# A change to a kernel

A Trainium2 kernel in raw Bass. Each change is traced through the code before it is run; then its result is given, and at the end why.

## The inputs

From the reference program:

~~~python
D_MODEL = 1024
BATCH = 1
SEQ = 256
DEPTH = 2
MEM_LEN = 256
ROPE_THETA = 500000.0
ROPE_FRAC = 4
LN_EPS = 1e-5
NEG_INF = -1e30
DEEPNORM_ALPHA = (2 * DEPTH) ** 0.25
DEEPNORM_BETA = (8 * DEPTH) ** -0.25
A_HEADS = 4
A_QK_DIM = D_MODEL // 32
A_V_DIM = 2 * A_QK_DIM
A_QBLK = 128
B_HEADS = 6
B_HEAD_DIM = D_MODEL // 16
B_GROUPS = ((128, 1), (512, 4), (2048, 16))
C_HEADS = 4
C_K_DIM = 3 * D_MODEL // 64
C_V_DIM = 3 * D_MODEL // 32
C_GATE_RANK = 16
C_GATE_TAU = 16.0
C_CHUNK = 16
IN_SPLITS = (
    A_HEADS * 2 * A_QK_DIM, A_HEADS * 2 * A_QK_DIM, A_HEADS * A_V_DIM,
    B_HEADS * B_HEAD_DIM, B_HEADS * B_HEAD_DIM, B_HEADS * B_HEAD_DIM,
    C_HEADS * C_K_DIM, C_HEADS * C_K_DIM, C_HEADS * C_V_DIM, C_HEADS * C_V_DIM,
    C_GATE_RANK,
)
IN_BOUNDS = tuple(int(c) for c in np.cumsum((0,) + IN_SPLITS))
IN_COLS = IN_BOUNDS[-1]
VALUE_SLOTS = (2, 5, 8)
XA_HEADS = 4
XA_HEAD_DIM = D_MODEL // XA_HEADS
N_EXPERTS = 8
TOP_K = 2
F_MOE = 7 * D_MODEL // 2
~~~

The reference program's inputs, by name, type and shape:

~~~text
x: float32 [1, 256, 1024]
mem: float32 [1, 256, 1024]
positions: int32 [1, 256]
w_in: float32 [2, 1024, 3088]
lam_q1: float32 [2, 32]
lam_k1: float32 [2, 32]
lam_q2: float32 [2, 32]
lam_k2: float32 [2, 32]
diff_norm_g: float32 [2, 64]
gla_wa2: float32 [2, 16, 192]
gla_ba: float32 [2, 192]
gla_norm_g: float32 [2, 96]
w_out: float32 [2, 1024, 1024]
ln_mix_g: float32 [2, 1024]
ln_mix_b: float32 [2, 1024]
xa_wq: float32 [2, 1024, 1024]
xa_wkv: float32 [2, 1024, 2048]
xa_wo: float32 [2, 1024, 1024]
ln_xa_g: float32 [2, 1024]
ln_xa_b: float32 [2, 1024]
ffd_w13: float32 [1, 1024, 5632]
ffd_w2: float32 [1, 2816, 1024]
moe_router: float32 [1, 1024, 8]
moe_w13: float32 [1, 8, 1024, 7168]
moe_w2: float32 [1, 8, 3584, 1024]
ln_ffn_g: float32 [2, 1024]
ln_ffn_b: float32 [2, 1024]
~~~

## The kernel

This version passes the check below. Parts that the changes do not touch are left out, as marked.

~~~python
import math
from contextlib import ExitStack
import numpy as np
import concourse.bass as bass
from concourse import mybir
F32 = mybir.dt.float32
I32 = mybir.dt.int32
F32R = mybir.dt.float32r
ALU = mybir.AluOpType
ACT = mybir.ActivationFunctionType
AX = mybir.AxisListType.X
P = 128
D = 1024
S = 256
T = S // P
KC = D // P
N = 512
DEPTH = 2
ALPHA = (2 * DEPTH) ** 0.25
EPS = 1e-5
# ... lines 21 to 32 left out
NE, F_MOE = 8, 3584
EXTRA = 3
ROPE = 8
RAW_SLOTS = 7
DENSE_SLOTS = 5
SPLIT_SLOTS = 3
RAW_ORDER = (6, 4, 0, 1, 2, 5, 3)
# ... lines 40 to 46 left out
DENSE_HALVES = [(l, n, g) for l in range(DEPTH) for n in range(L1 if l == 0 else MIX_PANELS)
# ... lines 48 to 80 left out
               for i, name in enumerate(SPLIT_HALVES)}
MOE_PAIRS = F_MOE // N
ITEM_HALVES = 6 * MOE_PAIRS
UNITS = 7
# ... lines 85 to 92 stand in the diff
LEVELS = 7
GSTEPS = LEVELS + 2
MAGIC = 1.5 * 2.0 ** 23
PI2 = (6.28125, 0.0019350051879882812, 3.0198e-07)
def shape_constants():
    i = np.arange(P)
    q = np.arange(S).reshape(T, P).T
    k = np.arange(S)
# ... lines 101 to 114 left out
    freq = (THETA ** (-np.arange(0, 2 * ROPE, 2, dtype=np.float32) / np.float32(2 * ROPE))).astype(np.float32)
# ... lines 116 to 119 left out
    zeros = np.zeros((P, D), np.float32)
    return {"zeros": zeros, "mask_a": mask_a, "mask_b": mask_b, "level": level, "square": square,
            "rows": np.ascontiguousarray(rows)}
def bass_decoder(nc, a, out):
    ctx = ExitStack()
    with ctx:
        def sb(name, shape, dt=F32):
# ... lines 127 to 132 stand in the diff
        ringf = ring[:, :, :].rearrange("p s n -> p (s n)")
        x = sb("x", [P, T, D])
        ln_gb = sb("ln_gb", [P, 2, D])
        square = sb("square", [P, 4, P])
        ident, before, ones, place = (square[:, n, :] for n in range(4))
        rows = sb("rows", [P, ROPE + NE + NE * NE])
        freq = rows[:, 0:ROPE]
        eid = rows[:, ROPE:ROPE + NE]
        earlier = rows[:, ROPE + NE:].rearrange("p (e f) -> p e f", e=NE)
        w_router = sb("w_router", [P, KC, NE])
        ln_cols = sb("ln_cols", [P, 2, KC])
        router_gb = sb("router_gb", [P, KC, 2 * NE])
        logit_gb = sb("logit_gb", [P, 2 * NE])
        stats = sb("stats", [P, T, 2, 6])
        mv = sb("mv", [P, T, 2])
# ... lines 148 to 154 stand in the diff
        row = sb("row", [P, T, NE])
        row_of = sb("row_of", [P, 2, T])
        row_i = sb("row_i", [P, 2, T], I32)
        row_step = sb("row_step", [P, 2, NE])
        kept = sb("kept", [P, 2, T])
        kept_w = sb("kept_w", [P, 2, T])
# ... lines 161 to 164 left out
        gates = sb("gates", [P, T, 12])
        slot = sb("slot", [P, T, 12])
# ... lines 167 to 170 left out
        with ExitStack() as scope:
# ... lines 172 to 179 left out
            accum = sbe("accum", [P, T, D])
            acc = accum[:, :, :]
            base = sbe("base", [P, D])[:, :]
            other = sbe("other", [P, D])[:, :]
# ... lines 184 to 186 left out
            back = sbe("back", [P, T, P])
            facts = sbe("facts", [P, T, 4])
            slot_facts = sbe("slot_facts", [P, 4])
            slot_i = sbe("slot_i", [P, 2], I32)
        with ExitStack() as scope:
            def twin(name, shape):
                return scope.enter_context(nc.sbuf_tensor(name, shape, F32R))
            late_r = twin("late_r", [P, 4 * KC * N])[:, :]
# ... lines 195 to 200 stand in the diff
        xT = sb("xT", [P, KC, S])
        tr = late[:, 0:4096].rearrange("p (b s) -> p b s", b=16)
        kT = late[:, 4096:6144].rearrange("p (c s) -> p c s", c=KC)
        v_mem = late[:, 6144:8192].rearrange("p (t d) -> p t d", t=T)
# ... lines 205 to 210 left out
        xa_lo = [late_r[:, c0:c0 + D].rearrange("p (c s) -> p c s", c=KC) for c0 in (11264, 4096)]
# ... lines 212 to 215 left out
        memT = sb("memT", [P, KC, S])
        centred = memT[:, 0:D // S, :].rearrange("p c s -> p (c s)")
        h = sb("h", [P, T, IN_COLS])
        hflat = h[:, :, :].rearrange("p t n -> p (t n)")
        h_hi = h_r[:, :, :].rearrange("p t n -> p (t n)")[:, 0:F_DENSE // P * S].rearrange("p (c s) -> p c s", s=S)
# ... lines 221 to 226 stand in the diff
        st = spare[:, 0:8 * P].rearrange("p (h b s) -> p h b s", b=4, h=2)
        stx = spare[:, 8 * P:12 * P].rearrange("p (b h s) -> p b h s", b=2, h=2)
        high = {"spare": ring_r[:, RAW_SLOTS - 1, :], "ring": ring_r[:, DENSE_SLOTS, :], "o_tok": late_r[:, 8192:10240], "dec_late": late_r[:, 12288:14336],
                "qk": qk_r[:, :, :, :].rearrange("p m n s -> p (m n s)"), "tr": late_r[:, 2048:4096],
                "dec_early": late_r[:, 10240:12288], "keys": late_r[:, 4096:6144], "v_mem": late_r[:, 6144:8192],
                "probs": late_r[:, 14336:16384], "xT": xT_r[:, :, :].rearrange("p c s -> p (c s)")}
        high_split = {"h_qk": h_r[:, :, A_Q:B_VAL].rearrange("p t (s n) -> p s t n", s=2)[:, :, :, 0:N],
                      "h_gate": h_r[:, :, 2 * D:3 * D].rearrange("p t (s n) -> p s t n", s=2)}
        pT = qk[:, 0, :, :].rearrange("p n s -> p (n s)").rearrange("p (c s) -> p c s", c=8)
        memT_lo = sb("memT_lo", [P, KC, S], F32R)[:, :, :]
        mask_a = sb("mask_a", [P, T, S])
        mask_b = sb("mask_b", [P, T, S])
        level = sb("level", [P, LEVELS, P // 2], I32)
        lamv = sb("lamv", [P, DEPTH, 4, AQ])
        g_a = sb("g_a", [P, DEPTH, AV])
        g_c = sb("g_c", [P, DEPTH, CV])
        ba = sb("ba", [P, DEPTH, CH * CK])
        wa2 = sb("wa2", [CR, DEPTH, CH * CK])
# ... lines 245 to 251 stand in the diff
        wr_split = sb("wr_split", [P, 2, KC, CR], F32R)
        wr_hi, wr_lo = (wr_split[:, m, :, :] for m in range(2))
        rankT = late[0:CR, 2048:2048 + S]
        decay_sum = sb("decay_sum", [P, 2, T, P])
# ... lines 256 to 268 left out
        ln_in = sem("ln_in")
# ... lines 270 to 308 left out
        var_ready, rstd_ready = sem("var_ready"), sem("rstd_ready")
        ln_done = sem("ln_done")
# ... lines 311 to 322 left out
        sel_ready, back_ready = sem("sel_ready"), sem("back_ready")
# ... lines 324 to 327 left out
        facts_psum, facts_taken, slots_moved = sem("facts_psum"), sem("facts_taken"), sem("slots_moved")
# ... lines 329 to 332 left out
        mean_ready = sem("mean_ready")
        vstep = sem("vstep")
        sstep = sem("sstep")
        pstep = sem("pstep")
        CONSTS = 13
        POWERS = 3 + 3 * T
        KV_ACT = 8
        TURN = {"x0": 0, "mem": 1}
        for l in range(DEPTH):
# ... lines 342 to 392 left out
        def logit_bank(t):
            return 2 * (acc_use(DEPTH - 1, MIX_PANELS - O_P) % 2) + 1 if t else 4
        def wait_used(engine, index):
            l, n, g = DENSE_HALVES[index]
            if n == L1 - 1:
                engine.wait_ge(w2_ready, T)
            elif g == 0 or n >= L1 - W2_P:
                own = sum(1 for m, k, c in DENSE_HALVES[:index + 1] if (c == 0 or k >= L1 - W2_P) and k != L1 - 1)
# ... lines 401 to 408 left out
        def cross_bank(t, i):
            return ps[:, 4 + 2 * t + i // 2, i % 2 * S:(i % 2 + 1) * S]
        sent = nc.dram_tensor("sent_rows", (NE + EXTRA + 1, P, D), F32).ap()
# ... lines 412 to 414 left out
        def _(sp):
# ... lines 416 to 424 left out
            def load_constants():
                for dst, src in (
                    (square[:, 1:4, :], a["square"][:, 1:4, :]),
                    (mask_a[:, :, :], a["mask_a"]), (mask_b[:, :, :], a["mask_b"]), (level[:, :, :], a["level"]),
                    (lamv[:, :, 0, :], a["lam_q1"].unsqueeze(0).to_broadcast([P, DEPTH, AQ])),
                    (lamv[:, :, 1, :], a["lam_k1"].unsqueeze(0).to_broadcast([P, DEPTH, AQ])),
                    (lamv[:, :, 2, :], a["lam_q2"].unsqueeze(0).to_broadcast([P, DEPTH, AQ])),
                    (lamv[:, :, 3, :], a["lam_k2"].unsqueeze(0).to_broadcast([P, DEPTH, AQ])),
                    (g_a[:, :, :], a["diff_norm_g"].unsqueeze(0).to_broadcast([P, DEPTH, AV])),
                    (g_c[:, :, :], a["gla_norm_g"].unsqueeze(0).to_broadcast([P, DEPTH, CV])),
                    (ba[:, :, :], a["gla_ba"].unsqueeze(0).to_broadcast([P, DEPTH, CH * CK])),
# ... lines 436 to 442 left out
            def clear_rows(part):
                each = (NE + EXTRA + 1) // KV_P
                for n in range(each * part, each * (part + 1)):
# ... lines 446 to 448 left out
            def load_ln(k):
                l, s = divmod(k, 3)
                g, b = (("ln_mix_g", "ln_mix_b"), ("ln_xa_g", "ln_xa_b"), ("ln_ffn_g", "ln_ffn_b"))[s]
                if k:
                    sp.wait_ge(ln_done, T * k)
                for n, w in enumerate((g, b)):
                    sp.dma_start(ln_gb[:, n, :], a[w][l:l + 1, :].to_broadcast([P, D])).then_inc(ln_in, 16)
# ... lines 456 to 466 left out
            for l in range(DEPTH):
                for n in range(L1 if l == 0 else MIX_PANELS):
# ... lines 469 to 473 left out
                    if l == DEPTH - 1 and IN_P <= n < IN_P + KV_P:
# ... lines 475 to 479 left out
                    if l == 0 and n == MIX_PANELS - 1:
                        for m, w in enumerate(("ln_xa_g", "ln_xa_b")):
                            sp.dma_start(ln_cols[:, m, :], a[w][DEPTH - 1].rearrange("(c p) -> p c", p=P),
# ... lines 483 to 485 left out
            def item_half(q, i, e):
# ... lines 487 to 493 left out
                slot = ring[:, RAW_ORDER[q % RAW_SLOTS], :].rearrange("p (c n) -> p c n", c=4 if q < 4 * MOE_PAIRS else 2)
                sp.dma_start(slot, src).then_inc(raw_in[q % RAW_SLOTS], 16)
# ... lines 496 to 510 left out
            for q, slot in enumerate(RAW_ORDER):
                if slot < DENSE_SLOTS:
                    wait_used(sp, max(i for i in range(len(DENSE_HALVES)) if i % DENSE_SLOTS == slot))
                elif slot == DENSE_SLOTS:
                    wait_used(sp, max(HALF_AT[name] for name in SPLIT_HALVES if HIGH_HOME[name] == "ring"))
                else:
                    sp.wait_ge(gla_out, T * DEPTH)
# ... lines 518 to 523 left out
            with sp.If(n_items > NE):
                with sp.Fori(NE, n_items) as i:
                    e = sp.value_load(table_i[0:1, bass.ds(i - (NE - 1), 1)], min_val=0, max_val=NE - 1)
                    item_halves(i, e)
            for t in range(T):
                sp.wait_ge(ln_done, T * 5 + t + 1)
                sp.dma_start(out[0, 0:S].rearrange("(t p) d -> p t d", p=P)[:, t, :], acc[:, t, :]).then_inc(out_done, 16)
            sp.wait_ge(out_done, 16 * T)
            sp.wait_ge(slots_moved, 32)
        @block.gpsimd
        def _(pool):
            pool.memset(above[:, 0, :, :, :], 1.0).then_inc(warm_set, 1)
            pool.memset(mhalf[:, :], -0.5).then_inc(pstep, 1)
            pool.memset(cpad[:, :, :, CK:64], 0.0).then_inc(pstep, 1)
            pool.wait_ge(pstep, 2)
            def clear(parity):
                pool.memset(qk[:, parity, 1, :], 0.0).then_inc(zeros_ready, 1)
            def power(k, c):
                pool.wait_ge(var_ready, k + 1)
                pool.tensor_tensor(rstd[:, c], var[:, c], mhalf[:, c], ALU.pow).then_inc(rstd_ready, 1)
            def send_rows():
                pool.wait_ge(rows_in, CLEARED)
                pool.wait_ge(rows_stored, 16)
                pool.wait_ge(ln_done, T * (3 * DEPTH - 1))
                pool.wait_ge(rows_known, 1)
                for t in range(T):
                    for c in range(2):
                        pool.wait_ge(lo_ready, SENT_AT[2 * t + c])
                        pool.indirect_dma_start(sent.rearrange("e p d -> (e p) d"),
                                                bass.IndirectOffsetOnAxis(row_i[:, c, t:t + 1], 0), x[:, t, :], None)\
                            .then_inc(rows_moved, 16)
            def fetch_rows():
                pool.wait_ge(facts_taken, 1)
                pool.wait_ge(fetch_ready, 1)
                pool.indirect_dma_start(other, None, sent.rearrange("e p d -> (e p) d"),
                                        bass.IndirectOffsetOnAxis(slot_i[:, 0:1], 0)).then_inc(slots_moved, 16)
                for n in range(2 * T):
                    t, c = divmod(n, 2)
                    if n >= 2:
# ... lines 563 to 568 stand in the diff
                power(POWERS * l, slice(0, 8))
                pool.wait_ge(pv_done, UNITS * (l + 1))
                clear(0)
                for t in range(T):
                    power(POWERS * l + 1 + t, slice(4 * t, 4 * t + 4))
                for n in range(3 * T):
# ... lines 575 to 581 stand in the diff
            pool.indirect_dma_start(out[0], bass.IndirectOffsetOnAxis(slot_i[:, 1:2], 0), base, None)\
                .then_inc(slots_moved, 16)
        @block.scalar
        def _(act):
            step = [0]
            def done(ins):
                step[0] += 1
                ins.then_inc(sstep, 1)
                act.wait_ge(sstep, step[0])
            def take(l, n, t, dst, signal):
# ... lines 592 to 597 left out
                act.sem_inc(acc_taken[b], 1)
# ... lines 599 to 650 left out
            for l in range(DEPTH):
                for n in range(IN_P):
# ... lines 653 to 669 left out
                    if n == 2:
                        act.wait_ge(rankT_psum, l + 1)
                        act.copy(rankT, ps[0:CR, 4, 0:S]).then_inc(rankT_sb, 1)
# ... lines 673 to 679 left out
                    if n == 4:
# ... lines 681 to 684 left out
                        if l == 0:
                            act.wait_ge(pstep, 2)
# ... lines 687 to 709 left out
                for u in range(UNITS):
                    if u == 4:
                        act.wait_ge(pv_done, UNITS * l + 4)
                        act.copy(o_tok[:, :, 0:S], ps[:, 0, :].rearrange("p (t n) -> p t n", t=T)).then_inc(oa_taken, 1)
# ... lines 714 to 726 left out
                    if u == 4:
                        act.wait_ge(dec_diff, l + 1)
                        act.wait_ge(oa_taken, l + 1)
                        act.activation(oa_sq, o_tok[:, :, 0:S], ACT.Square).then_inc(oa_squared, 1)
# ... lines 731 to 743 left out
                for hp in range(2):
                    act.copy(stx[:, :, hp, :], ps[:, 4 + 2 * hp, 0:S].rearrange("p (b s) -> p b s", b=2))\
# ... lines 746 to 800 left out
                if l == 0:
                    for n in range(FFN_CHUNKS + 1):
                        if n < FFN_CHUNKS:
                            w = min(N, F_DENSE - n * N)
                            for t in range(T):
# ... lines 806 to 811 left out
                                act.sem_inc(acc_taken[t], 1)
# ... lines 813 to 837 left out
            act.sem_inc(g_taken, 1)
# ... lines 839 to 846 left out
            def sum_tokens(i, t):
# ... lines 848 to 854 left out
                act.activation(unread, acc[:, t, :], ACT.Square, bias=var[:, 5 + 2 * t:6 + 2 * t],
                               accum_out=var[:, t:t + 1]).then_inc(mean_ready, 1)
            def item(i, first=False, final=False):
                for q in range(SPLIT_SLOTS if first else 0, ITEM_HALVES):
# ... lines 859 to 862 left out
                    if final and q == 17:
                        act.sem_inc(fetch_ready, 1)
# ... lines 865 to 892 left out
        def _(dve):
            step = [0]
            def done(ins):
                step[0] += 1
                ins.then_inc(vstep, 1)
                dve.wait_ge(vstep, step[0])
            signal_count = {h_dve.name: 0, q_dve.name: 0}
            def take(l, n, t, dst, signal):
# ... lines 901 to 906 left out
                dve.sem_inc(acc_taken[b], 1)
# ... lines 908 to 913 left out
            def norm_of(columns, width):
                done(dve.tensor_scalar(var[:, columns], var[:, columns], 1.0 / width, EPS, ALU.mult, ALU.add))
                dve.sem_inc(var_ready, 1)
            def layer_norm(k, xx, t):
# ... lines 918 to 920 left out
                dve.sem_inc(var_ready, 1)
                dve.wait_ge(ln_in, 32 * (k + 1))
                done(dve.scalar_tensor_tensor(xx, xx, mv[:, t, 0:1], ln_gb[:, 0, :], ALU.subtract, ALU.mult))
                l, s = divmod(k, 3)
                dve.wait_ge(rstd_ready, POWERS * l + 4 + T * s + t)
                done(dve.scalar_tensor_tensor(xx, xx, rstd[:, t:t + 1], ln_gb[:, 1, :], ALU.mult, ALU.add))
                dve.sem_inc(ln_done, 1)
            def residual(l, n0, n, t):
# ... lines 929 to 933 left out
                dve.sem_inc(acc_taken[b], 1)
                done(dve.bn_stats(stats[:, t, n, :], xs))
            x_turns, dense_splits = [0], [0]
            def turn_split(m, tiles=range(T), low_into=None, high=x_hi, low=x_lo):
                for t in tiles:
                    for g in range(2):
# ... lines 940 to 943 left out
                        dve.tensor_tensor(into, ps[:, 4 + 2 * t + g, :].rearrange("p (c s) -> p c s", c=4),
                                          high[at].bitcast(F32), ALU.subtract).then_inc(tp_taken[2 * t + g], 1)
            def split_low(count):
                for _ in range(count):
# ... lines 948 to 950 left out
                    dve.tensor_tensor(as_high(low_half(*name), *name), as_high(raw_half(*name), *name),
                                      high_half(*name).bitcast(F32), ALU.subtract).then_inc(dense_lo, 1)
                    dense_splits[0] += 1
            def low(q, i):
                dve.wait_ge(hi_ready, ITEM_HALVES * i + (q + 1))
                dve.tensor_tensor(w_lo[:, q % SPLIT_SLOTS, :], ring[:, RAW_ORDER[q % RAW_SLOTS], :],
                                  w_hi[:, q % SPLIT_SLOTS, :].bitcast(F32), ALU.subtract).then_inc(lo_ready, 1)
# ... lines 958 to 981 left out
            dve.sem_inc(angles, 1)
# ... lines 983 to 1008 left out
            for l in range(DEPTH):
                lam_init = 0.8 - 0.6 * math.exp(-0.3 * l)
                for n in range(IN_P):
# ... lines 1012 to 1020 left out
                    if n == 1:
                        dve.wait_ge(wr_high, l + 1)
                        dve.tensor_tensor(wr_lo, w_rank[:, l, :, :], wr_hi.bitcast(F32), ALU.subtract).then_inc(wr_ready, 1)
# ... lines 1024 to 1029 left out
                    if n == 1:
# ... lines 1031 to 1033 left out
                        dve.sem_inc(lam_dots, 1)
                        done(dve.tensor_scalar(g_a[:, l, :], g_a[:, l, :], 1.0 - lam_init, None, ALU.mult))
                    if n == 2:
# ... lines 1037 to 1040 left out
                        dve.sem_inc(rope_done, 1)
                    if n == 3:
# ... lines 1043 to 1047 left out
                        dve.sem_inc(z_abs, 1)
# ... lines 1049 to 1054 left out
                        if l == 0:
                            dve.wait_ge(pstep, 2)
# ... lines 1057 to 1074 left out
                def masked_max(u):
# ... lines 1076 to 1088 left out
                    dve.sem_inc(score_taken, 1)
# ... lines 1090 to 1097 left out
                    dve.sem_inc(max_ready, 1)
# ... lines 1099 to 1114 left out
                for u in range(UNITS):
# ... lines 1116 to 1126 left out
                    if u == 4:
# ... lines 1128 to 1130 left out
                        dve.sem_inc(dec_diff, 1)
                    if u == 5:
# ... lines 1133 to 1137 left out
                        dve.wait_ge(rstd_ready, POWERS * l + 1)
# ... lines 1139 to 1152 left out
                def products(s):
                    half = P if s > LEVELS else P >> s
                    qs, ks = (qk_all[:, 2 * S * n:2 * S * (n + 1)].rearrange("p (m w) -> p m w", w=2 * half) for n in range(2))
                    ds = dec[:, s - 1, :].rearrange("p (m w) -> p m w", w=2 * half)
# ... lines 1157 to 1163 left out
                    dve.tensor_tensor(qk[:, s % 2, 1, :].rearrange("p (m w) -> p m w", w=2 * half)[:, :, lower],
                                      ks[:, :, lower], ds[:, :, lower], ALU.mult).then_inc(level_ready, 1)
                def combine(s):
# ... lines 1167 to 1180 left out
                    dve.sem_inc(level_taken, 1)
# ... lines 1182 to 1185 left out
                dve.sem_inc(dilated_taken, 1)
# ... lines 1187 to 1201 left out
                for t in range(T):
                    dve.wait_ge(rstd_ready, POWERS * l + t + 2)
                    oc = o_tok[:, t, S + BH * BD:D].rearrange("p (h k) -> p h k", h=CH)
                    done(dve.tensor_tensor(oc, ps[:, 2 + t, 0:CH * CV].rearrange("p (h k) -> p h k", h=CH),
                                           rstd[:, 4 * t:4 * t + 4].unsqueeze(2).to_broadcast([P, CH, CV]), ALU.mult))
                    oc = o_tok[:, t, S + BH * BD:D]
                    done(dve.tensor_tensor(oc, oc, h[:, t, C_G:C_RANK], ALU.mult))
                    dve.sem_inc(mixed, 1)
# ... lines 1210 to 1228 left out
                def cross_max(t):
                    dve.wait_ge(xs_ready, T * l + t + 1)
                    banks = ps[:, 4 + 2 * t:6 + 2 * t, :].rearrange("p b (i s) -> p (b i) s", i=2)
                    done(dve.tensor_reduce(nmax[:, t, :], banks, AX, ALU.max, negate=True))
                    done(dve.tensor_scalar(nmax[:, t, :], nmax[:, t, :], XD ** -0.5, None, ALU.mult))
                    dve.sem_inc(xmax_ready, 1)
                def cross_output(t):
# ... lines 1236 to 1244 left out
                    dve.sem_inc(xo_taken, 1)
# ... lines 1246 to 1273 left out
                else:
                    pairs = [P, NE, NE]
                    def centre(t):
                        done(dve.bn_aggr(mv[:, t, :], stats[:, t, :, :]))
                        done(dve.tensor_scalar(var[:, t:t + 1], mv[:, t, 1:2], EPS, None, ALU.add))
                        dve.sem_inc(var_ready, 1)
                        dve.wait_ge(ln_in, 32 * (3 * l + 2))
                        done(dve.scalar_tensor_tensor(centred, x[:, t, :], mv[:, t, 0:1], ln_gb[:, 0, :],
                                                      ALU.subtract, ALU.mult))
                    def rstd_of(t):
                        dve.wait_ge(rstd_ready, POWERS * l + 4 + T + t)
                    def scale(t, g):
                        at = slice(g * N, (g + 1) * N)
                        dve.wait_ge(tp_ready[2 * t + g], TURN["x2", l] + 1)
                        done(dve.scalar_tensor_tensor(x[:, t, at], centred[:, at], rstd[:, t:t + 1], ln_gb[:, 1, at],
                                                      ALU.mult, ALU.add))
                    def choose(t):
                        dve.wait_ge(logit_psum, t + 1)
                        done(dve.scalar_tensor_tensor(lg[:, 1, t], logit_gb[:, 0:NE], mv[:, t, 0:1],
                                                      ps[:, logit_bank(t), 0:NE], ALU.mult, ALU.subtract))
                        rstd_of(t)
                        done(dve.scalar_tensor_tensor(lg[:, 0, t], lg[:, 1, t], rstd[:, t:t + 1],
                                                      logit_gb[:, NE:2 * NE], ALU.mult, ALU.subtract))
                        done(dve.tensor_tensor(above[:, 0, t], lg[:, 0, t].unsqueeze(2).to_broadcast(pairs),
                                               lg[:, 0, t].unsqueeze(1).to_broadcast(pairs), ALU.subtract))
                        done(dve.scalar_tensor_tensor(above[:, 1, t], above[:, 0, t], 0.0, earlier,
                                                      ALU.is_equal, ALU.mult))
                        done(dve.scalar_tensor_tensor(above[:, 0, t], above[:, 0, t], 0.0, above[:, 1, t],
                                                      ALU.is_gt, ALU.add))
                        done(dve.tensor_reduce(order[:, t, :], above[:, 0, t], AX, ALU.add))
                        done(dve.tensor_scalar(chosen[:, t, :], order[:, t, :], 2.0, None, ALU.is_lt))
                        dve.sem_inc(chosen_ready, 1)
                    def first_select(t, signal):
                        dve.wait_ge(rank2_psum, t + 1)
                        done(dve.scalar_tensor_tensor(slot[:, t, 0:NE], ps[:, 5 - t, 0:NE], 1.0,
                                                      chosen[:, t, :], ALU.add, ALU.mult))
                        dve.tensor_scalar(sel[:, t, :], place, slot[:, t, 0:1], None, ALU.is_equal).then_inc(signal, 1)
                    done(dve.memset(slot[:, :, :], -1.0))
# ... lines 1312 to 1316 left out
                    dve.sem_inc(ln_done, 1)
# ... lines 1318 to 1328 left out
                    dve.sem_inc(ln_done, 1)
                if l == 0:
                    for n in range(FFN_CHUNKS + 1):
                        if n < FFN_CHUNKS:
# ... lines 1333 to 1335 left out
                            for t in range(T):
# ... lines 1337 to 1344 left out
                                dve.sem_inc(acc_taken[2 + t], 1)
# ... lines 1346 to 1349 left out
                        if n >= 1:
                            m = n - 1
                            c = min(4, F_DENSE // P - 4 * m)
                            for t in range(T):
                                at = (slice(None), slice(4 * m, 4 * m + c), slice(t * P, (t + 1) * P))
                                dve.wait_ge(h_split, 2 * m + t + 1)
                                dve.tensor_tensor(h_lo[at],
                                                  ps[:, 4 + 2 * (m % 2) + t, 0:c * P].rearrange("p (c s) -> p c s", c=c),
                                                  h_hi[at].bitcast(F32), ALU.subtract).then_inc(hT_sb[t], 1)
# ... lines 1359 to 1366 left out
                    dve.sem_inc(router_scaled, 1)
                    for t in range(T):
                        dve.wait_ge(w2_ready, t + 1)
                        for n in range(2):
                            xs = x[:, t, n * N:(n + 1) * N]
                            done(dve.scalar_tensor_tensor(xs, xs, ALPHA, ps[:, t + 2 * n, :], ALU.mult, ALU.add))
                            done(dve.bn_stats(stats[:, t, n, :], xs))
# ... lines 1374 to 1384 left out
            dve.sem_inc(he_ready, 1)
            def misc_low(j, i, hi, lo, split, count):
                b = j % 2
                dve.wait_ge(split, count)
                dve.tensor_tensor(lo, ps[:, 6 + b, :].rearrange("p (c s) -> p c s", c=4), hi.bitcast(F32),
                                  ALU.subtract).then_inc(misc_taken[b], 1)
# ... lines 1391 to 1395 left out
            def gate_logits():
                for c in range(2):
                    done(dve.tensor_scalar(oh[:, c], order[:, :, :], float(c), None, ALU.is_equal))
                    done(dve.tensor_tensor(lg[:, 1], oh[:, c], lg[:, 0], ALU.mult))
                    done(dve.tensor_reduce(rmx[:, c, :], lg[:, 1], AX, ALU.add))
                done(dve.tensor_tensor(rmx[:, 2, :], rmx[:, 0, :], rmx[:, 1, :], ALU.subtract))
                dve.sem_inc(gate_diff, 1)
            def gate_weights():
# ... lines 1404 to 1407 left out
                done(dve.memset(gates[:, :, :], 0.0))
                done(dve.tensor_tensor(gates[:, :, 0:NE], oh[:, 0], over(rmx[:, 0, :]), ALU.mult))
                done(dve.tensor_tensor(rtmp[:, :, :], oh[:, 1], over(rmx[:, 1, :]), ALU.mult))
                done(dve.tensor_tensor(gates[:, :, 0:NE], gates[:, :, 0:NE], rtmp[:, :, :], ALU.add))
            def extra_items(part):
                if part == 0:
                    dve.wait_ge(count_psum, 1)
                    done(dve.tensor_scalar(cnt[:, 0, :], ps[:, 4, 32:32 + NE], float(P), None, ALU.is_gt))
                    done(dve.tensor_tensor_scan(cnt[:, 1, :], ones[:, 0:NE], cnt[:, 0, :], 0.0, ALU.mult, ALU.add))
                    done(dve.tensor_scalar(table[:, 0:1], cnt[:, 1, NE - 1:NE], float(NE), None, ALU.add))
                    done(dve.tensor_tensor(cnt[:, 2, :], cnt[:, 1, :], cnt[:, 0, :], ALU.subtract))
                elif part <= EXTRA:
                    r = part - 1
                    done(dve.tensor_scalar(wr[:, r, :], cnt[:, 2, :], float(r), None, ALU.is_equal))
# ... lines 1422 to 1424 left out
                    done(dve.tensor_reduce(table[:, r + 1:r + 2], cnt[:, 3, :], AX, ALU.add))
                    done(dve.tensor_tensor(rtmp[:, :, :], gates[:, :, 0:NE], wb, ALU.mult))
                    done(dve.tensor_reduce(gates[:, :, NE + r:NE + r + 1].rearrange("p t o -> p (t o)"), rtmp[:, :, :], AX, ALU.add))
                    done(dve.tensor_scalar(rtmp[:, :, :], slot[:, :, 0:NE], float(P), None, ALU.subtract))
                    done(dve.tensor_tensor(rtmp[:, :, :], rtmp[:, :, :], wb, ALU.mult))
                    done(dve.tensor_reduce(slot[:, :, NE + r:NE + r + 1].rearrange("p t o -> p (t o)"), rtmp[:, :, :], AX, ALU.add))
                else:
# ... lines 1432 to 1434 left out
                    dve.sem_inc(table_ready, 1)
            def row_places():
                done(dve.tensor_tensor(row_step[:, 0, :], cnt[:, 2, :], eid, ALU.subtract))
                done(dve.tensor_scalar(row_step[:, 0, :], row_step[:, 0, :], float(NE - 1), float(P), ALU.add, ALU.mult))
                done(dve.tensor_scalar(row_step[:, 1, :], eid, float(P), -1.0, ALU.mult, ALU.add))
                done(dve.scalar_tensor_tensor(row[:, :, :], slot[:, :, 0:NE], float(P),
                                              row_step[:, 0, :].unsqueeze(1).to_broadcast(full), ALU.is_gt, ALU.mult))
                done(dve.tensor_tensor(row[:, :, :], row[:, :, :], slot[:, :, 0:NE], ALU.add))
                done(dve.tensor_tensor(row[:, :, :], row[:, :, :], row_step[:, 1, :].unsqueeze(1).to_broadcast(full), ALU.add))
                for c in range(2):
# ... lines 1445 to 1478 stand in the diff
                done(dve.tensor_scalar(kf, rf, row_step[:, 0, 0:1], None, ALU.is_lt))
                done(dve.tensor_tensor(kept_w[:, :, :], kept[:, :, :], rmx[:, 0:2, :], ALU.mult))
                done(dve.scalar_tensor_tensor(kept[:, :, :], row_of[:, :, :], float(P), kept[:, :, :], ALU.add, ALU.mult))
                done(dve.tensor_copy(kept_i[:, :, :], kept[:, :, :]))
            def combine_rows(n):
# ... lines 1484 to 1486 left out
                dve.scalar_tensor_tensor(acc[:, t, :], (xg, y_out)[c], kept_w[:, c, t:t + 1], acc[:, t, :],
                                         ALU.mult, ALU.add).then_inc(rows_known, 1)
            def item(i, first=False, final=False):
                for q in range(SPLIT_SLOTS if first else 0, ITEM_HALVES):
# ... lines 1491 to 1493 left out
                    if first and q == 5:
                        dve.tensor_scalar(acc, x[:, :, :], ALPHA, None, ALU.mult).then_inc(acc_init, 1)
                    if first and q == 6:
                        gate_weights()
                    if first and q in EXTRAS_AT:
                        extra_items(EXTRAS_AT.index(q))
                    if final and q in COMBINED_AT:
                        combine_rows(COMBINED_AT.index(q))
# ... lines 1502 to 1507 left out
                        dve.tensor_tensor(hge[:, n % 2, :], sge[:, n % 2, :], ps[:, 2 * (n % 2) + 1, :], ALU.mult)\
                            .then_inc(he_ready, 1)
                    if first and q == 9:
                        row_places()
# ... lines 1512 to 1531 stand in the diff
                                 MOE_PAIRS * i + (n + 1))
                    if q in GATHERED_AT and not final:
                        g = GATHERED_AT.index(q)
                        gather_low(i, 7, g, 2 * i + (g + 3))
            item(0, first=True)
            last = dve.value_load(table_i[0:1, 4:5], min_val=NE - 1, max_val=NE + EXTRA - 1)
# ... lines 1538 to 1544 stand in the diff
                else:
                    dve.wait_ge(half_used, ITEM_HALVES * last + (ITEM_HALVES + SPLIT_SLOTS))
# ... lines 1547 to 1557 stand in the diff
                for g in range(2):
                    b = 2 * t + g
                    if m:
                        pe.wait_ge(tp_taken[b], m)
                    for c in range(4):
# ... lines 1563 to 1603 left out
            def piece(l, i, chunks=range(KC)):
# ... lines 1605 to 1614 left out
                for step in chunks:
# ... lines 1616 to 1620 left out
                    for k in parts:
# ... lines 1622 to 1624 left out
                        for m, (p, q) in enumerate(HI_LO):
# ... lines 1626 to 1628 left out
                            if n < 2:
                                ins = pe.matmul(ps[:, piece_bank(i), block * S:(block + 1) * S],
# ... lines 1631 to 1648 left out
            for l in range(DEPTH):
# ... lines 1650 to 1664 left out
                else:
# ... lines 1666 to 1668 left out
                    pe.wait_ge(ln_done, T * 3 * l)
# ... lines 1670 to 1681 left out
                for m, (p, q) in enumerate(HI_LO):
                    for k in range(KC):
                        ins = pe.matmul(ps[0:CR, 4, 0:S], (wr_hi, wr_lo)[q][:, k, :], (x_hi, x_lo)[p][:, k, :],
# ... lines 1685 to 1757 left out
                def values(u):
# ... lines 1759 to 1762 left out
                    for t in range(T):
                        if u < 4 and t != u % 2:
                            continue
                        for j in range(2):
                            if u < 4:
                                hd = 2 * (u // 2) + j
                                o, v0 = ps[:, 0, t * S + AV * hd:t * S + AV * (hd + 1)], A_VAL + AV * hd
# ... lines 1770 to 1880 left out
                pe.wait_ge(ln_done, T * 3 * l + 1)
# ... lines 1882 to 1914 left out
                def turn_x(name, norm, t):
                    pe.wait_ge(ln_done, T * norm + t + 1)
# ... lines 1917 to 2006 left out
                else:
# ... lines 2008 to 2030 left out
                    def gather_tile(t, g):
                        if t == 0:
                            pe.wait_ge(sel_first, 1)
                        else:
                            pe.wait_ge(sel_ready, 1)
                            if g == 1:
                                pe.wait_ge(ln_done, T * (3 * l + 2))
# ... lines 2038 to 2090 left out
            pe.sem_inc(half_used, SPLIT_SLOTS)
# ... lines 2092 to 2102 left out
            def facts_of_slots(i):
                pe.wait_ge(back_ready, 1)
# ... lines 2105 to 2108 left out
            def item(i, first=False, final=False):
# ... lines 2110 to 2128 left out
                for q in range(4 * MOE_PAIRS, ITEM_HALVES):
# ... lines 2130 to 2134 left out
                    if q == 4 * MOE_PAIRS and final:
                        pe.wait_ge(facts_taken, 1)
# ... lines 2137 to 2179 left out
~~~

## The check

Each version is built for the chip and then run in the instruction-level simulator with its race detector on. The run must end, and the outputs must be finite and agree with the reference within bounds. A version can fail by a data race, a semaphore race, a deadlock, NaN or inf, wrong values, a read of memory that it has not written, or a refusal by the build. The simulator fills memory that was never written with NaN and refuses most reads of bytes that still belong to an earlier tile.

## Change 1, to the kernel above

~~~diff
--- before.py
+++ after.py
@@ -85,8 +85,8 @@
 TURNED_AT = [4 * n + 11 for n in range(MOE_PAIRS - 1)] + [35]
 GATHERED_AT = [37, 40]
 COMBINED_AT = [20, 24, 28, 32]
-BACK_AT, FACTS_AT, FACTS_TAKEN_AT, BASE_AT, OTHER_AT = 3, 9, 11, 2, 26
-SUMMED_AT, SETTLED_AT, CENTRED_AT, SCALED_AT = [29, 34], [30, 36], [31, 38], [34]
+BACK_AT, FACTS_AT, FACTS_TAKEN_AT, BASE_AT = (3, 4, 5), 9, 11, 2
+SUMMED_AT = [29, 34]
 MISC_USES = (5, 4)
 EXTRAS_AT = [8, 11, 15, 19, 23]
 SENT_AT = [13, 17, 21, 25]
@@ -127,6 +127,7 @@
             return ctx.enter_context(nc.sbuf_tensor(name, shape, dt))
         def sem(name):
             return ctx.enter_context(nc.semaphore(name))
+        lg = sb("lg", [P, 2, T, NE])
         with ExitStack() as scope:
             ring_r = scope.enter_context(nc.sbuf_tensor("ring_r", [P, RAW_SLOTS, HALF], F32R))
         ring = sb("ring", [P, RAW_SLOTS, HALF])
@@ -148,7 +149,6 @@
         var = sb("var", [P, 8])
         rstd = sb("rstd", [P, 8])
         mhalf = sb("mhalf", [P, 8])
-        lg = sb("lg", [P, 2, T, NE])
         above = sb("above", [P, 2, T, NE, NE])
         order = sb("order", [P, T, NE])
         oh = sb("oh", [P, 2, T, NE])
@@ -195,6 +195,7 @@
             xT_r = twin("xT_r", [P, KC, S])
             memT_hi = twin("memT_r", [P, KC, S])[:, :, :]
             h_r = twin("h_r", [P, T, IN_COLS])
+            twin("ang_r", [P, 2 * T * ROPE])
             twin("cpad_r", [P, T, 3 * CH, 64])
             qk_r = twin("qk_r", [P, 2, 2, 2 * S])
         late = sb("late", [P, 4 * KC * N])[:, :]
@@ -221,6 +222,7 @@
         h_lo = late_r[:, 2048:2048 + F_DENSE // P * S].rearrange("p (c s) -> p c s", s=S)
         q_tok = h[:, :, 0:D]
         o_xa = h[:, :, D:2 * D]
+        ang = sb("ang", [P, 2, T, ROPE])
         cpad = sb("cpad", [P, T, 3 * CH, 64])
         qk = sb("qk", [P, 2, 2, 2 * S])
         spare = ring[:, RAW_SLOTS - 1, :]
@@ -245,7 +247,6 @@
         w_rank = sb("w_rank", [P, DEPTH, KC, CR])
         pos_i = sb("pos_i", [P, T], I32)
         pos = sb("pos", [P, T])
-        ang = sb("ang", [P, 2, T, ROPE])
         angr = sb("angr", [P, 2, T, ROPE])
         trig = sb("trig", [P, 2, T, ROPE])
         rt = s4[:, 0, :, 0:T * 24 * 4].rearrange("p n (t k) -> p n t k", t=T)
@@ -563,6 +564,15 @@
                         pool.wait_ge(rows_known, n)
                     pool.indirect_dma_start((xg, y_out)[c], None, sent.rearrange("e p d -> (e p) d"),
                                             bass.IndirectOffsetOnAxis(kept_i[:, c, t:t + 1], 0)).then_inc(rows_moved, 16)
+            def norm_rows(t, rstd_count):
+                pool.wait_ge(ln_in, 32 * 6)
+                pool.wait_ge(rstd_ready, rstd_count)
+                pool.tensor_scalar(acc[:, t, :], acc[:, t, :], mv[:, t, 0:1], rstd[:, t:t + 1], ALU.subtract, ALU.mult)\
+                    .then_inc(pstep, 1)
+                pool.wait_ge(pstep, 2 * t + 4)
+                pool.tensor_tensor(acc[:, t, :], acc[:, t, :], ln_gb[:, 0, :], ALU.mult).then_inc(pstep, 1)
+                pool.wait_ge(pstep, 2 * t + 5)
+                pool.tensor_tensor(acc[:, t, :], acc[:, t, :], ln_gb[:, 1, :], ALU.add).then_inc(ln_done, 1)
             for l in range(DEPTH):
                 pool.wait_ge(scores_ready, UNITS * l + 1)
                 clear(1)
@@ -575,7 +585,19 @@
                     if l == DEPTH - 1 and n == 2 * T:
                         send_rows()
                         fetch_rows()
+                    last_norm = l == DEPTH - 1 and n >= 2 * T
+                    if n == 2 * T and last_norm:
+                        pool.wait_ge(slots_moved, 16)
+                        pool.tensor_scalar(other, other, slot_facts[:, 2:3], None, ALU.mult).then_inc(pstep, 1)
+                        pool.wait_ge(pstep, 3)
+                        pool.tensor_tensor(base, base, other, ALU.add).then_inc(facts_taken, 1)
+                    if last_norm:
+                        pool.wait_ge(mean_ready, n % T + 1)
+                        pool.tensor_scalar(var[:, n % T:n % T + 1], var[:, n % T:n % T + 1], 1.0 / D, EPS, ALU.mult, ALU.add)\
+                            .then_inc(var_ready, 1)
                     power(POWERS * l + 3 + n, slice(n % T, n % T + 1))
+                    if last_norm:
+                        norm_rows(n % T, POWERS * l + 4 + n)
             power(POWERS * DEPTH, slice(T, T + 1))
             pool.wait_ge(out_done, 16 * T)
             pool.wait_ge(ln_done, T * 6 + 1)
@@ -1445,34 +1467,23 @@
                     done(dve.tensor_tensor(rtmp[:, :, :], oh[:, c], row[:, :, :], ALU.mult))
                     done(dve.tensor_reduce(row_of[:, c, :], rtmp[:, :, :], AX, ALU.add))
                 dve.tensor_copy(row_i[:, :, :], row_of[:, :, :]).then_inc(rows_known, 1)
-            def find_facts(i):
-                for t in range(T):
-                    done(dve.tensor_scalar(back[:, t, :], place, slot[:, t, bass.ds(i, 1)], None, ALU.is_equal))
-                    done(dve.tensor_copy(facts[:, t, 3:4], gates[:, t, bass.ds(i, 1)]))
-                done(dve.tensor_reduce(facts[:, :, 0], kept[:, :, :].rearrange("p c t -> p t c"), AX, ALU.add))
-                done(dve.tensor_reduce(facts[:, :, 2], kept_w[:, :, :].rearrange("p c t -> p t c"), AX, ALU.add))
-                done(dve.tensor_reduce(slot_facts[:, 0:1], before, AX, ALU.add))
-                for t in range(T):
-                    done(dve.tensor_scalar(facts[:, t, 1:2], slot_facts[:, 0:1], -1.0, float((t + 1) * P - 1 - S),
-                                           ALU.mult, ALU.add))
-                dve.sem_inc(back_ready, 1)
+            def find_facts(i, part):
+                if part < T:
+                    dve.tensor_scalar(back[:, part, :], place, slot[:, part, bass.ds(i, 1)], None, ALU.is_equal)
+                    done(dve.tensor_copy(facts[:, part, 3:4], gates[:, part, bass.ds(i, 1)]))
+                else:
+                    dve.tensor_reduce(facts[:, :, 0], kept[:, :, :].rearrange("p c t -> p t c"), AX, ALU.add)
+                    dve.tensor_reduce(facts[:, :, 2], kept_w[:, :, :].rearrange("p c t -> p t c"), AX, ALU.add)
+                    done(dve.tensor_reduce(slot_facts[:, 0:1], before, AX, ALU.add))
+                    for t in range(T):
+                        ins = dve.tensor_scalar(facts[:, t, 1:2], slot_facts[:, 0:1], -1.0, float((t + 1) * P - 1 - S),
+                                                ALU.mult, ALU.add)
+                    ins.then_inc(back_ready, 1)
             def take_facts():
                 dve.wait_ge(facts_psum, 1)
                 done(dve.tensor_copy(slot_facts[:, :], ps[:, 4, 0:4]))
                 done(dve.tensor_scalar(slot_facts[:, 1:2], slot_facts[:, 1:2], float(S), None, ALU.add))
                 dve.tensor_copy(slot_i[:, :], slot_facts[:, 0:2]).then_inc(facts_taken, 1)
-            def settle(t):
-                dve.wait_ge(mean_ready, t + 1)
-                done(dve.tensor_scalar(var[:, t:t + 1], var[:, t:t + 1], 1.0 / D, EPS, ALU.mult, ALU.add))
-                dve.sem_inc(var_ready, 1)
-            def centre_rows(rows_in_place, mean):
-                dve.wait_ge(ln_in, 32 * 6)
-                done(dve.scalar_tensor_tensor(rows_in_place, rows_in_place, mean, ln_gb[:, 0, :], ALU.subtract, ALU.mult))
-            def scale_rows(rows_in_place, use, column):
-                dve.wait_ge(rstd_ready, POWERS * DEPTH - T + use + 1)
-                done(dve.scalar_tensor_tensor(rows_in_place, rows_in_place, rstd[:, column:column + 1], ln_gb[:, 1, :],
-                                              ALU.mult, ALU.add))
-                dve.sem_inc(ln_done, 1)
             def kept_rows():
                 done(dve.tensor_scalar(row_step[:, 0, 0:1], table[:, 4:5], float(P), None, ALU.mult))
                 kf, rf = (v.rearrange("p c t -> p (c t)") for v in (kept[:, :, :], row_of[:, :, :]))
@@ -1512,20 +1523,10 @@
                     if final and q == BASE_AT:
                         dve.wait_ge(rows_in, 16 * i + CLEARED)
                         done(dve.tensor_scalar(base, xg, ALPHA, None, ALU.mult))
-                    if final and q == BACK_AT:
-                        find_facts(i)
+                    if final and q in BACK_AT:
+                        find_facts(i, BACK_AT.index(q))
                     if final and q == FACTS_TAKEN_AT:
                         take_facts()
-                    if final and q == OTHER_AT:
-                        dve.wait_ge(slots_moved, 16)
-                        done(dve.scalar_tensor_tensor(base, other, slot_facts[:, 2:3], base, ALU.mult, ALU.add))
-                    if final and q in SETTLED_AT:
-                        settle(SETTLED_AT.index(q))
-                    if final and q in CENTRED_AT:
-                        t = CENTRED_AT.index(q)
-                        centre_rows(acc[:, t, :], mv[:, t, 0:1])
-                    if final and q in SCALED_AT:
-                        scale_rows(acc[:, 0, :], 0, 0)
                     if q in TURNED_AT:
                         n = TURNED_AT.index(q)
                         misc_low(n, i, he_hi[:, 4 * n:4 * n + 4, :], he_lo[:, 4 * n:4 * n + 4, :], he_split,
@@ -1538,7 +1539,8 @@
             with dve.Fori(1, last) as i:
                 item(i)
             item(last, final=True)
-            scale_rows(acc[:, 1, :], 1, 1)
+            dve.wait_ge(facts_taken, 2)
+            dve.wait_ge(rstd_ready, POWERS * DEPTH)
             for n in range(2):
                 if n == 0:
                     dve.wait_ge(y_half, last + 1)
@@ -1547,11 +1549,14 @@
                 at = slice(n * N, (n + 1) * N)
                 done(dve.scalar_tensor_tensor(base[:, at], ps[:, 4 + n, :], slot_facts[:, 3:4], base[:, at], ALU.mult, ALU.add))
                 done(dve.bn_stats(stats[:, 0, n, :], base[:, at]))
-            done(dve.bn_aggr(mv[:, 0, :], stats[:, 0, :, :]))
-            done(dve.tensor_scalar(var[:, T:T + 1], mv[:, 0, 1:2], EPS, None, ALU.add))
+            done(dve.bn_aggr(slot_facts[:, 0:2], stats[:, 0, :, :]))
+            done(dve.tensor_scalar(var[:, T:T + 1], slot_facts[:, 1:2], EPS, None, ALU.add))
             dve.sem_inc(var_ready, 1)
-            centre_rows(base, mv[:, 0, 0:1])
-            scale_rows(base, T, T)
+            dve.wait_ge(ln_in, 32 * 6)
+            done(dve.scalar_tensor_tensor(base, base, slot_facts[:, 0:1], ln_gb[:, 0, :], ALU.subtract, ALU.mult))
+            dve.wait_ge(rstd_ready, POWERS * DEPTH + 1)
+            done(dve.scalar_tensor_tensor(base, base, rstd[:, T:T + 1], ln_gb[:, 1, :], ALU.mult, ALU.add))
+            dve.sem_inc(ln_done, 1)
         @block.tensor
         def _(pe):
             def turn_tile(m, src, t):
~~~

### Trace

1. Hunks in order.
   - Constants: `BACK_AT` becomes (3, 4, 5). `OTHER_AT`, `SETTLED_AT`, `CENTRED_AT` and `SCALED_AT` go.
   - `lg` (2·2·8·4 = 128 bytes) moves in front of `ring`. `ang` (128 bytes) moves between `h` and `cpad`, with an `ang_r` twin.
   - Pool gains `norm_rows` and, at l = 1, n = 4 and 5, work on `other`, `base`, `var` and `acc`. It touches `pstep`, `facts_taken`, `var_ready`, `ln_done`, `slots_moved` and `mean_ready`.
   - DVE loses `settle`, `centre_rows`, `scale_rows` and the `OTHER_AT` update. `find_facts` is split in three parts with fewer `done` calls.
   - The DVE tail waits `facts_taken` 2 and `rstd_ready` 18, and puts `bn_aggr` into `slot_facts[:, 0:2]`.

2. Layout. Does each twin still lie on its partner? The twin order is late_r, xT_r, memT_r, h_r, ang_r, cpad_r, qk_r. The real order is late, xT, memT, h, ang, cpad, qk. `ang_r` is 2·T·ROPE = 32 elements of 4 bytes, and `ang` is [2, 2, 8], also 32. So `cpad` and `qk` both shift 128 bytes in both chains and stay matched. `lg` comes before both `ring_r` and `ring`, so that pair matches as well. The net total is unchanged, since both buffers are only moved.

3. Overlays. The `sbe` buffers of the earlier scope overlay this region, and some of their sizes are in left-out lines, so which one touches `ang` cannot be formed. `ang` is named for the angles. The printed `dve.sem_inc(angles, 1)` stands before the layer loop, which suggests early use only, but its reads are left out. This remains a small open point.

4. `pstep`. Two memsets give 2, and pool waits for 2. Scaling `other` makes it 3, and `pool.wait_ge(pstep, 3)` follows. For t = 0 the first op makes 4 against `2 * t + 4` = 4, and the multiply makes 5 against 5. For t = 1 they make 6 against 6 and 7 against 7. ACT and DVE wait only for 2 at l == 0, which is the two memsets. The counts agree.

5. `var_ready`, with POWERS = 3 + 3·2 = 9. At l = 1, n = 4, k = 9 + 3 + 4 = 16 and `power` waits for 17. Before that, `power(15)` waited for 16, so pool's own increment is the 17th. At n = 5 pool's increment is the 18th and the wait is 18. The last `power(18)` waits for 19, which DVE posts in its tail. Could DVE post early and satisfy 17 or 18? No: `dve.wait_ge(rstd_ready, POWERS * DEPTH)` holds it until 18 powers are done.

6. `rstd_ready`. `norm_rows(0, 17)` follows power 16, whose increment is the 17th; `norm_rows(1, 18)` follows power 17. The read of `rstd[:, t:t + 1]` is therefore fenced even though both ops are on Pool. The Trainium skill's GPSIMD page says consecutive Pool instructions are not a barrier between cores; the waits at pstep 4 and 5 are present. These ops also read only their own partitions.

7. `ln_done`. DVE reaches 10 before the final norm. Pool's two adds make 11 and 12, and DVE makes 13. SP waits for 11 and 12. Could DVE's increment stand in for 12? DVE first waits `rstd_ready` at POWERS * DEPTH + 1 = 19. That comes from `power(18)`, which sits behind the add of t = 1 on Pool. Each Q7 core is strict FIFO, so completion of the later instruction on all cores means the add is finished. Pool's final wait, T * 6 + 1 = 13, comes after both.

8. `facts_taken`. DVE's `take_facts` makes 1. Pool's fetch and PE's wait need 1. Pool's `base` add makes 2, after pool itself waited for 1 in `fetch_rows`. DVE waits for 2 before touching `base`. The two increments are ordered.

9. `base` and `other`. DVE writes `base` at q = 2 under `done`, and `take_facts` at q = 11 comes later, so pool's read is ordered by `facts_taken`. `other` is filled by the first indirect DMA, and pool waits `slots_moved` 16. The second DMA on that semaphore is issued only at the end, so 16 means that whole transfer. `slot_facts[:, 2:3]` was written by `take_facts` before its increment.

10. `acc` and `mv`. Pool rewrites `acc[:, t, :]` after `mean_ready` t + 1, posted by ACT's Square, which reads the same rows. ACT's wait for the combine and the writer of `mv[:, t, 0:1]` are in left-out lines 848 to 854. The removed `settle` waited for the same value before DVE used `mv` and `var`, so the fence is carried over to the engine that now reads. Could DVE's tail overwrite `mv[:, 0]` while pool reads it? The tail now writes `slot_facts[:, 0:2]` instead. Columns 0 and 1 were last read by the copy to `slot_i`, before `facts_taken` 1; column 2 is released by `facts_taken` 2; column 3 is untouched by the aggregate.

11. `ln_gb` is read by pool after `ln_in` 32·6 = 192, the full count of six load pairs. `load_ln(5)` needs only `ln_done` 10. No later load overwrites it.

12. `find_facts`. `back[:, part, :]` is written without a semaphore, then a tensor_copy under `done` writes other bytes. PE reads `back` and `facts` after `back_ready`, on part 2's last op. Is an unsignalled write covered? VectorE is strict FIFO in the PSUM page, and several later ops complete between. The dependent read, `slot_facts[:, 0:1]`, keeps its `done`. The first tensor_scalar of part 2's loop has no reader on DVE, and the second, at t = 1, carries the increment.

13. Circular waits. Pool stalls in `fetch_rows` for `rows_known` 3, met by `combine_rows(1)` at q = 24. Then it waits for `mean_ready` 1 and 2 from ACT near q = 29 and 34. DVE's item waits for none of the new pool results; only its tail does, after q = 41. PE's remaining work to `y_half` has no printed wait on pool's norm. SP's stores need 11 and 12 only. No cycle appears.

14. Operands. Pool gets tensor_scalar with [P, 1] fp32 scalars and tensor_tensor, all in SBUF and none in PSUM. Both pointer scalars, `mv` and `rstd`, share fp32.

15. Weighing. The riskiest new accesses are pool's in-place norm of `acc` and the shared increments of `ln_done`. They are closed by `pool.wait_ge(mean_ready, n % T + 1)` and by DVE's wait for `rstd_ready` 19. What remains is the moved `ang` under an unseen overlay, and the unsignalled `back` writes. A pass is expected.

Verdict before the run: it passes the check (chance of passing: 83 in 100).

### Result

The version passed the check. It also gave the right result on a Trainium2 chip.

## Why change 1 passed

A near version failed with a semaphore race:

~~~text
SemaphoreRace: DVE (I-5139) increments semaphore 200:var_ready from 18 to 19 and is not ordered after Pool (I-1226)'s wait for it >= 17, which can be met by Pool (I-1224) (incremented it to 17) and also by this update: on hardware the wait may pass after either.
~~~

From that version to this one:

~~~diff
--- before.py
+++ after.py
@@ -1541,4 +1541,5 @@
             item(last, final=True)
             dve.wait_ge(facts_taken, 2)
+            dve.wait_ge(rstd_ready, POWERS * DEPTH)
             for n in range(2):
                 if n == 0:
~~~

The place most easily broken is `var_ready`, which now has two writers at the end. Pool makes the counts 17 and 18 itself, then waits for them in `power(16)` and `power(17)`. DVE makes 19 in its tail.

The DVE wait `dve.wait_ge(facts_taken, 2)` is not enough. Pool posts that increment before its first new `var_ready` increment, so DVE could reach `dve.sem_inc(var_ready, 1)` while Pool still stands before its wait for 17.

The line that keeps it right is `dve.wait_ge(rstd_ready, POWERS * DEPTH)`. POWERS is 9, so it asks for 18, the number of `power` calls up to k = 17. Each posts `rstd_ready` only behind its own `var_ready` wait, so DVE's increment comes after both.

The near version lacks only this line. Its message says so: DVE's step from 18 to 19 "is not ordered after Pool (I-1226)'s wait for it >= 17", which Pool's own I-1224 or this update could meet. The rule comes from that message: an increment from another engine that can meet a wait, and that the wait does not count, must be ordered after the wait or after the increments that it counts.

The trace in hindsight. The forecast was right. Step 5 decided it: it asked whether DVE could post early and closed on the wait for 18, the very line that the near version lacks.

Step 15 names `ln_done` and the in-place norm as riskiest; the near run shows `var_ready` as the weak point, which step 5 had already closed.

Step 3 left the overlay under `ang` open, and step 10 relied on left-out lines for the writer of `mv` and ACT's sums. Step 13 partly rests on unseen waits. The simulator pass settles these doubts for the checker, and the correct run on the chip agrees. The unsignalled `back` writes of step 12 raised no race.

To carry over. When an engine takes over increments of a semaphore that it also waits on, check that the other engine's later increment waits for a signal posted behind those waits or behind the increments that they count, not one posted ahead of both.
